# A change to a kernel

A Trainium2 kernel in Tile. Each change is traced through the code before it is run; then its result is given, and at the end why.

## The inputs

From the reference program:

~~~python
D_MODEL = 1024
BATCH = 1
SEQ = 2048
DEPTH = 1
DEC_BATCH = 1
DEC_SEQ = 32
PAST_LEN = 1024
CHUNK = 64
SB_HEADS = 8
SB_HEAD_DIM = 64
SB_WIDTH = SB_HEADS * SB_HEAD_DIM
SB_BLOCK = 128
RW_HEADS = 8
RW_HEAD_DIM = 64
RW_WIDTH = RW_HEADS * RW_HEAD_DIM
DECAY_LORA = 64
AAA_LORA = 64
GATE_LORA = 160
RW_SHIFT_WIDTH = 3 * RW_WIDTH + DECAY_LORA + AAA_LORA + GATE_LORA
PROJ_WIDTH = 3 * SB_WIDTH + RW_SHIFT_WIDTH
FFN_HIDDEN = -(-8 * D_MODEL // (3 * 256)) * 256
RMS_EPS = 1e-6
GN_EPS = 64e-5
DECAY_SCALE = math.exp(-0.5)
kernel_name = 'hybrid_stickbreak_rwkv7_stream_step'
_drawn_inputs = setup_inputs
def setup_inputs(seed: int = 0) -> dict:
    key = jax.random.key(seed)
    ks = jax.random.split(key, 26)
    nrm = lambda i, shape, scale: scale * jax.random.normal(ks[i], shape, jnp.float32)
    L = DEPTH
    return {
        'x_prompt': nrm(0, (BATCH, SEQ, D_MODEL), 1.0),
        'x_sample': nrm(1, (DEC_BATCH, DEC_SEQ, D_MODEL), 1.0),
        'cache_k': nrm(2, (L, DEC_BATCH, PAST_LEN, SB_HEADS, SB_HEAD_DIM), 1.0),
        'cache_v': nrm(3, (L, DEC_BATCH, PAST_LEN, SB_HEADS, SB_HEAD_DIM), 1.0),
        'state_wkv': nrm(4, (L, DEC_BATCH, RW_HEADS, RW_HEAD_DIM, RW_HEAD_DIM), 0.3),
        'state_shift': nrm(5, (L, DEC_BATCH, 1, RW_SHIFT_WIDTH), 1.0),
        'norm_mix_g': 1.0 + nrm(6, (L, D_MODEL), 0.02),
        'w_in': nrm(7, (L, D_MODEL, PROJ_WIDTH), D_MODEL ** -0.5),
        'mu_shift': jax.random.uniform(ks[8], (L, RW_SHIFT_WIDTH), jnp.float32),
        'w0': nrm(9, (L, RW_WIDTH), 0.5),
        'w_decay_up': nrm(10, (L, DECAY_LORA, RW_WIDTH), 0.1 * DECAY_LORA ** -0.5),
        'a0': nrm(11, (L, RW_WIDTH), 0.1),
        'w_aaa_up': nrm(12, (L, AAA_LORA, RW_WIDTH), 0.1 * AAA_LORA ** -0.5),
        'w_gate_up': nrm(13, (L, GATE_LORA, RW_WIDTH), GATE_LORA ** -0.5),
        'k_k': 0.85 + nrm(14, (L, RW_WIDTH), 0.02),
        'k_a': 1.0 + nrm(15, (L, RW_WIDTH), 0.02),
        'r_k': nrm(16, (L, RW_HEADS, RW_HEAD_DIM), 0.1),
        'ln_x_w': 1.0 + nrm(17, (L, RW_WIDTH), 0.02),
        'ln_x_b': nrm(18, (L, RW_WIDTH), 0.02),
        'w_out': nrm(19, (L, D_MODEL, D_MODEL), D_MODEL ** -0.5),
        'norm_ffn_g': 1.0 + nrm(20, (L, D_MODEL), 0.02),
        'w_gate': nrm(21, (L, D_MODEL, FFN_HIDDEN), D_MODEL ** -0.5),
        'w_up': nrm(22, (L, D_MODEL, FFN_HIDDEN), D_MODEL ** -0.5),
        'w_down': nrm(23, (L, FFN_HIDDEN, D_MODEL), FFN_HIDDEN ** -0.5),
        'norm_final_g': 1.0 + nrm(24, (D_MODEL,), 0.02),
    }
def setup_inputs(seed=0):
    import zlib
    import numpy as np
    out = dict(_drawn_inputs(seed))
    spreads = {}
    factors = {'w_decay_up': 5.176,
     'k_k': 64.0,
     'k_a': 2.72,
     'ln_x_w': 8.0,
     'ln_x_b': 8.0,
     'norm_ffn_g': 4.481,
     'norm_final_g': 8.138,
     'cache_k': 3.085}
    for name, (base, spread) in spreads.items():
        noise = np.random.default_rng([zlib.crc32(name.encode()), seed]).standard_normal(out[name].shape)
        drawn = base * np.exp(spread * noise) if base else spread * noise
        out[name] = jnp.asarray(drawn.astype(out[name].dtype))
    for name, factor in factors.items():
        out[name] = (out[name] * factor).astype(out[name].dtype)
    return out
~~~

## The kernel

This version passes the check below. Parts that the changes do not touch are left out, as marked.

~~~python
import math
from contextlib import ExitStack, contextmanager
import concourse.bass as bass
import concourse.tile as tile
from concourse import mybir
from concourse.masks import make_identity
from concourse._compat import with_exitstack
F32 = mybir.dt.float32
F32R = mybir.dt.float32r
AF = mybir.ActivationFunctionType
ALU = mybir.AluOpType
AX = mybir.AxisListType
PSUM = bass.MemoryType.PSUM
DRAM = bass.MemoryType.DRAM
P = 128
D = 1024
KT = D // P
# ... lines 18 to 21 left out
H = 8
# ... lines 23 to 27 left out
CH = 64
NCH = TP // CH
MX = 768
# ... lines 31 to 42 left out
def kernel_body(ctx: ExitStack, tc: tile.TileContext, x_prompt, x_sample, cache_k, cache_v,
                            state_wkv, state_shift, norm_mix_g, w_in, mu_shift, w0, w_decay_up, a0,
                            w_aaa_up, w_gate_up, k_k, k_a, r_k, ln_x_w, ln_x_b, w_out, norm_ffn_g,
                            w_gate, w_up, w_down, norm_final_g,
# ... lines 47 to 49 left out
    PE, ACT, DVE, POOL, SP = nc.tensor, nc.scalar, nc.vector, nc.gpsimd, nc.sync
# ... lines 51 to 68 left out
    mixT_d = dp.tile([D, TT], F32, name="mixT_d")
    x1_d = dp.tile([1408, D], F32, name="x1_d")
    h2_d = dp.tile([TT - 1408, D], F32, name="h2_d")
    bc_d = {(g, i): dp.tile([384, 512], F32, name=f"bc{g}{i}_d") for g in (1, 2) for i in range(7)}
    const = ctx.enter_context(tc.tile_pool(name="const", bufs=1))
    ident = const.tile([P, P], F32, name="ident")
    make_identity(nc, ident)
    neghalf = const.tile([P, H], F32, name="neghalf")
    POOL.memset(neghalf, -0.5)
# ... lines 78 to 80 left out
    POOL.tensor_copy(identr, ident)
# ... lines 82 to 89 left out
    def split(hi, lo, src, eng=None):
        ACT.copy(hi, src)
        (eng or DVE).tensor_tensor(lo, src, f32(hi), ALU.subtract)
    def rms_rstd(pool, ss, n, scale):
        r = pool.tile([P, 1], F32, tag="rstd", name="rstd", bufs=6)
        POOL.tensor_scalar(ss[:n], ss[:n], scale, 1e-6, ALU.mult, ALU.add)
        POOL.tensor_tensor(r[:n], ss[:n], neghalf[:n, 0:1], ALU.pow)
        return r
    with tc.tile_pool(name="pa0", bufs=1) as pe, tc.tile_pool(name="pa1", bufs=1) as pa, \
            tc.tile_pool(name="pa2", bufs=2) as pb, tc.tile_pool(name="pa3", bufs=1, side="right") as pr, \
            tc.tile_pool(name="psA", bufs=5, space=PSUM) as psA, \
            tc.tile_pool(name="psT", bufs=3, space=PSUM) as psT:
        def r4(name):
            return pe.tile([P, D], F32, tag="r4", name=name, bufs=2)
        def x4(name):
            return pr.tile([P, D], F32, tag="x", name=name, bufs=4)
        gb = pe.tile([P, D], F32, name="gb")
        xready = {}
        def prep_x(sb, T0, ti, n):
            xt = x4("xt")
            SP.dma_start(xt[:n], xP[T0 + ti * P:T0 + ti * P + n, :] if n == P else xS)
            ss = pb.tile([P, 1], F32, tag="ss", name="ss", bufs=6)
            junk = pe.tile([P, D], mybir.dt.bfloat16, tag="junk", name="junk", bufs=1)
            ACT.activation(junk[:n], xt[:n], AF.Square, accum_out=ss[:n])
            xready[sb, ti] = (xt, rms_rstd(pb, ss, n, 1.0 / D), n)
        def norm_x(sb, ti):
            xt, rstd, n = xready[sb, ti]
            if rstd is not None:
                DVE.scalar_tensor_tensor(xt[:n], xt[:n], rstd[:n], gb[:n], ALU.mult, ALU.mult)
                xready[sb, ti] = (xt, None, n)
            return xt
        for ti in range(2):
            prep_x(0, 0, ti, P)
            if ti == 1:
                SP.dma_start(gb, norm_mix_g.to_broadcast([P, D]))
        rows = r4("prow")[:, 0:P]
        DVE.memset(rows, 0.0)
        R_MU, R_ST, R_W0, R_A0, R_KK, R_KA, R_RK, R_PV, R_VE = 0, 15, 30, 34, 38, 42, 46, 50, 64
        cols = pe.tile([P, P], F32, name="pcols")
        def load_rows():
# ... lines 130 to 133 left out
            for r0, src in ((R_W0, w0[0]), (R_A0, a0[0]), (R_KK, k_k[0]), (R_KA, k_a[0]),
                            (R_RK, r_k[0].rearrange("h d -> (h d)"))):
                SP.dma_start(rows[r0:r0 + 4, :], src.rearrange("(r p) -> r p", p=P))
        def load_cols():
            pcol = psT.tile([P, 512], F32, tag="tr", name="pcol")
            PE.transpose(pcol[:, 0:P], rows, ident)
            DVE.tensor_copy(cols, pcol[:, 0:P])
        def col(r):
            return cols[:, r:r + 1]
# ... lines 143 to 145 left out
        DVE.memset(shs, 0.0)
        prevc = pa.tile([P, 15], F32, name="prevc")
        DVE.memset(prevc, 0.0)
        mneg = pe.tile([P, MX + 2], F32, tag="df", name="mneg")[:, 0:P]
        POOL.memset(mneg, NEG)
        POOL.affine_select(mneg, mneg, [[1, P]], ALU.is_ge, 0.0, base=0, channel_multiplier=-1)
        POOL.tensor_copy(mnegr, mneg)
        for j in range(4):
            POOL.tensor_copy(mnegs[32 * j:32 * j + 32, :], mneg[0:32, 0:32])
        m64 = pe.tile([P, MX], mybir.dt.bfloat16, name="m64")
        mA = pe.tile([P, P], F32, name="mA")
        POOL.memset(mA, 1.0)
        for r in (0, 64):
            POOL.affine_select(mA[r:r + 64, 0:64], mA[r:r + 64, 0:64], [[1, 64]], ALU.is_gt, 0.0,
                               base=0, channel_multiplier=-1)
            POOL.affine_select(mA[r:r + 64, 64:128], mA[r:r + 64, 64:128], [[1, 64]], ALU.is_ge, 0.0,
# ... lines 162 to 172 stand in the diff
        wdec = pe.tile([P, 512], F32R, name="wdec")
        waaa = pe.tile([P, 512], F32R, name="waaa")
        wlow = pe.tile([P, 512], F32R, name="wlow")
        def low_rank_weights():
            for wt, src, r in ((wdec, w_decay_up[0], 0), (waaa, w_aaa_up[0], 64)):
                raw = r4("rawl")
                SP.dma_start(raw[0:64, 0:512], src)
                SP.dma_start(raw[64:128, 0:512], src)
                ACT.copy(wt, raw[:, 0:512])
                DVE.tensor_tensor(wlow[r:r + 64], raw[r:r + 64, 0:512], f32(wt[r:r + 64]), ALU.subtract)
        order = [("dwda", 0, W3 + 1536, P), ("dg", 0, W3 + 1664, P), ("dg2", 0, W3 + 1792, 32)]
        for c in range(4):
            for nm, base in (("k", W3 + 512), ("r", W3), ("q", 0), ("v", W3 + 1024), ("ka", 512), ("va", 1024)):
                order.append((nm, c, base + c * P, P))
        NG = len(order)
        early = [x for x in order if x[0] in ("dwda", "dg", "dg2", "k", "r", "v")]
# ... lines 189 to 213 left out
        def defer(n, fn):
            later.append([n, fn])
# ... lines 216 to 221 left out
        def superblock(sb, T0, NTILE):
            NP = NTILE * P
            NT = NP + (TS if sb == 0 else 0)
            WT = NP + (CH if sb == 0 else 0)
            NC = WT // CH
# ... lines 227 to 230 left out
            hh = pa.tile([P, KT, MX], F32R, tag="hh", name=f"hh{sb}")
            hl = pa.tile([P, KT, MX], F32R, tag="hl", name=f"hl{sb}")
            todo = list(enumerate(tiles))
            ahead = [2, 3] if sb == 0 else []
            def need(cols_):
                while todo and todo[0][1][0] < cols_:
                    ti, (t0, n) = todo.pop(0)
                    if (sb, ti) not in xready:
                        prep_x(sb, T0, ti, n)
                    xt = norm_x(sb, ti)
                    xready.pop((sb, ti))
                    if ti + 4 < len(tiles):
                        ahead.append(ti + 4)
                    for q in range(2):
                        pt = psT.tile([P, 4, P], F32, tag="tr", name="pt")
                        for k in range(4):
                            kt = 4 * q + k
                            PE.transpose(pt[:, k, 0:n], xt[:n, kt * P:(kt + 1) * P], ident[:n, :n])
# ... lines 249 to 252 left out
                while ahead:
                    ti = ahead.pop(0)
                    if (sb, ti) not in xready and ti in [t[0] for t in todo]:
                        prep_x(sb, T0, ti, tiles[ti][1])
            def tok_major(dst, src, copy):
                for q0 in range(0, len(tiles), 4):
                    pt = psT.tile([P, 4, P], F32, tag="tr", name="ptok")
                    m = min(q0 + 4, NTILE) - q0
                    for ti in range(q0, min(q0 + 4, len(tiles))):
                        t0, n = tiles[ti]
                        PE.transpose(pt[0:n, ti - q0, :], src[:, t0:t0 + n], ident)
# ... lines 264 to 267 left out
            def colgroup(w, wd, evac):
                wh, wl = w
                for si, (s0, s1) in enumerate(slices):
                    need(s1)
                    if sb == 0 and si == 1 and not later:
                        load_cols()
                    ps = psA.tile([P, 512], F32, tag="mm", name="mm")
                    i = 0
                    for a_, b_ in ((wh, hh), (wl, hh), (wh, hl)):
                        for kt in range(KT):
                            PE.matmul(ps[0:wd, 0:s1 - s0], a_[:, kt, 0:wd], b_[:, kt, s0:s1],
                                      start=i == 0, stop=i == 3 * KT - 1)
                            i += 1
                    evac(ps, s0, s1)
            def shift_group(w, ri, wd, dst):
                xp = pe.tile([P, MX + 2], F32, tag="xp", name="xp", bufs=2)
                ACT.copy(xp[0:wd, 0:1], prevc[0:wd, ri:ri + 1])
                def evac(ps, s0, s1):
                    e = min(s1, NP)
                    ACT.copy(xp[0:wd, 1 + s0:1 + e], ps[0:wd, 0:e - s0])
                    if s1 > NP:
                        ACT.copy(xp[0:wd, NP + 2:NP + 2 + TS], ps[0:wd, NP - s0:s1 - s0])
# ... lines 290 to 293 left out
                df = pe.tile([P, MX + 2], F32, tag="df", name="df")
# ... lines 295 to 297 left out
                DVE.scalar_tensor_tensor(dst[0:wd, 0:NP], df[0:wd, 0:NP], mu, xp[0:wd, 1:NP + 1],
                                         ALU.mult, ALU.add)
                if sb == 0:
                    ACT.copy(shs[0:wd, ri:ri + 1], xp[0:wd, NP + 1 + TS:NP + 2 + TS])
                    DVE.scalar_tensor_tensor(dst[0:wd, NP:NT], df[0:wd, NP + 1:NP + 1 + TS], mu,
                                             xp[0:wd, NP + 2:NP + 2 + TS], ALU.mult, ALU.add)
            def c3(t):
                return t[:, 0:WT].rearrange("p (c t) -> p c t", t=CH)
            def chunk_dst(dram_fn, j0, n, src):
                np_ = min(j0 + n, NCP) - j0
                if np_ > 0:
                    SP.dma_start(dram_fn(ch0 + j0, np_), src(0, np_))
                if j0 + n > NCP:
                    SP.dma_start(dram_fn(NCH, 1), src(n - 1, 1))
            thst = pe.tile([P, MX], F32R, tag="thst", name="thst")
            dast = pe.tile([P, MX], F32R, tag="dast", name="dast")
            sgt = pe.tile([P, 2, MX], F32R, tag="KB", name="sgt")
            sgh, sgl = sgt[:, 0], sgt[:, 1]
            sg2 = pe.tile([P, 2, MX], F32R, tag="QR", name="sg2")[0:96, 0]
            bon = pa.tile([P, 6, H], F32, tag="bon", name="bon", bufs=2)
            live = {}
            def g_dwda(w, c):
                dwda = pe.tile([P, MX], F32, tag="t_a", name="dwda")
                shift_group(w, 12, P, dwda)
                th = pe.tile([P, MX], F32, tag="t_b", name="th")
# ... lines 323 to 328 left out
            def g_dg(w, c):
                dg = pe.tile([P, MX], F32, tag="av", name="dg")
# ... lines 331 to 333 left out
            def g_dg2(w, c):
                dg2 = pe.tile([P, MX], F32, tag="kk", name="dg2")
# ... lines 336 to 339 left out
                wgt = pr.tile([P, 2, MX], F32R, tag="hl6", name="wgt", bufs=1).rearrange("p a b -> p (a b)")
                wg = [wgt[:, i * 512:(i + 1) * 512] for i in range(3)]
                raw = r4("rawg")
# ... lines 343 to 348 left out
                def gate():
                    for ti, (t0, n) in enumerate(tiles):
                        ps = psA.tile([P, 512], F32, tag="mm", name="gps")
                        for i, (a_, b_) in enumerate(((sgh, wg[0]), (sgl, wg[0]), (sgh, wg[1]),
                                                      (sg2, wg[2][0:96]))):
                            PE.matmul(ps[0:n], a_[:, t0:t0 + n], b_, start=i == 0, stop=i == 3)
                        gg = x4("gg0")
                        ACT.copy(gg[0:n, 0:512], ps[0:n])
                        tk = T0 + t0 if n == P else TP
                        SP.dma_start(g_d[tk:tk + n], gg[0:n, 0:512])
                defer(2, gate)
            def g_k(w, c):
                cs0 = c * P
                kr = pe.tile([P, MX], F32, tag="kr", name="kr")
                live["kr"] = kr
                shift_group(w, 4 + c, P, kr)
                def stage1():
                    sg = pe.tile([P, MX], F32, tag="t_a", name="sg")
                    av = pe.tile([P, MX], F32, tag="av", name="av")
                    for (s0, s1) in slices:
                        both = [(psA.tile([P, 512], F32, tag="mm", name="lora"), *x) for x in
                                ((wdec, thst, sg, R_W0, 0), (waaa, dast, av, R_A0, 64))]
                        for ps, wt, st, dst, r0, r in both:
                            PE.matmul(ps[:, 0:s1 - s0], wt[:, cs0:cs0 + P], st[:, s0:s1], start=True, stop=False)
                        for ps, wt, st, dst, r0, r in both:
                            PE.matmul(ps[:, 0:s1 - s0], wlow[r:r + 64, cs0:cs0 + P], st[r:r + 64, s0:s1],
                                      start=False, stop=True)
                        for ps, wt, st, dst, r0, r in both:
                            ACT.activation(dst[:, s0:s1], ps[:, 0:s1 - s0], AF.Sigmoid, bias=col(r0 + c))
                    if sb == 0:
                        for t in (kr, sg, av):
                            POOL.memset(t[:, NT:WT], 0.0)
                    cs = pe.tile([P, MX], F32, tag="t_b", name="cs")
                    DVE.tensor_tensor_scan(cs[:, 0:WT], m64[:, 0:WT], sg[:, 0:WT], 0.0, ALU.mult, ALU.add)
                    tmp = pe.tile([P, MX], F32, tag="t_a", name="tmp")
                    ACT.activation(tmp[:, 0:WT], kr[:, 0:WT], AF.Square, scale=col(R_KK + c))
                    defer(1, lambda: stage2(av, cs, tmp))
                def stage2(av, cs, tmp):
                    E65 = pe.tile([P, 12, 65], F32, tag="E65", name="E65")
                    Em = pe.tile([P, MX], F32, tag="Em", name="Em")
                    POOL.memset(E65[:, :, 0:1], 1.0)
                    ACT.activation(E65[:, 0:NC, 1:65], c3(cs), AF.Exp, scale=-DS)
                    ACT.activation(Em[:, 0:WT], cs[:, 0:WT], AF.Exp, scale=DS)
                    for e in range(2):
# ... lines 393 to 412 stand in the diff
                    POOL.tensor_tensor(QR[:, 0:NC, 64:128], c3(rr), E65[:, 0:NC, 1:65], ALU.mult)
                    POOL.tensor_tensor(kk[:, 0:WT], kk[:, 0:WT], av[:, 0:WT], ALU.mult)
                    POOL.tensor_tensor(KB[:, 0:NC, 64:128], c3(kk), c3(Em), ALU.mult)
                    DVE.tensor_scalar(av[:, 0:WT], av[:, 0:WT], -1.0, col(R_KA + c), ALU.add, ALU.mult)
                    DVE.scalar_tensor_tensor(kr[:, 0:WT], av[:, 0:WT], 1.0, kr[:, 0:WT], ALU.add, ALU.mult)
                    POOL.tensor_tensor(KB[:, 0:NC, 0:64], c3(kr), c3(Em), ALU.mult)
                    DVE.scalar_tensor_tensor(rr[:, 0:WT], rr[:, 0:WT], col(R_RK + c), kr[:, 0:WT],
                                             ALU.mult, ALU.mult)
                    chunk_dst(lambda a, m: QR_d[a:a + m, c].rearrange("j p t -> p j t"), 0, NC,
                              lambda o, m: QR[:, o:o + m, :])
                    defer(3, lambda: scores(rr, KB, QR))
                def scores(rr, KB, QR):
                    psb = psT.tile([P, 512], F32, tag="tr", name="psb")
                    for ti, (t0, n) in enumerate(tiles):
                        PE.matmul(psb[0:n, 2 * ti:2 * ti + 2], rr[:, t0:t0 + n], bones2, start=True, stop=True)
                    ACT.copy(bon[:, 0:NTILE, 2 * c:2 * c + 2],
                                    psb[:, 0:2 * NTILE].rearrange("p (t h) -> p t h", h=2))
                    if sb == 0:
                        ACT.copy(bon[0:TS, NTILE, 2 * c:2 * c + 2], psb[0:TS, 2 * NTILE:2 * NTILE + 2])
                    for j0 in range(0, NC, 4):
                        nj = min(4, NC - j0)
                        pt = psT.tile([P, 4, P], F32, tag="tr", name="ptk")
                        for j in range(nj):
                            PE.transpose(pt[:, j, :], KB[:, j0 + j, :], ident)
# ... lines 437 to 440 left out
                        a4 = r4("a4").rearrange("p (j e t) -> p j e t", j=4, e=2)
                        pss = [psA.tile([P, 4, P], F32, tag="mm", name=f"a4ps{e}") for e in range(2)]
                        for j in range(nj):
                            for e, ps in enumerate(pss):
                                PE.matmul(ps[:, j, :], KB[64 * e:64 * e + 64, j0 + j, :],
                                          QR[64 * e:64 * e + 64, j0 + j, :], start=True, stop=True)
                        for e, ps in enumerate(pss):
                            DVE.tensor_tensor(a4[:, 0:nj, e, :], ps[:, 0:nj, :],
                                              mA.unsqueeze(1).to_broadcast([P, nj, P]), ALU.mult)
# ... lines 450 to 453 left out
                defer(1, stage1)
            def g_r(w, c):
                rr = pe.tile([P, MX], F32, tag="rr", name="rr")
                live["rr"] = rr
                shift_group(w, c, P, rr)
                if sb == 0:
                    POOL.memset(rr[:, NT:WT], 0.0)
            def inverse(c):
# ... lines 462 to 473 left out
                def part(i0, i1):
                    for i in range(i0, i1):
# ... lines 476 to 478 left out
                        DVE.tensor_tensor(tv, At[0:n, i, i + 1:32].unsqueeze(2).to_broadcast([n, m, i + 1]),
                                          Ti[0:n, i, 0:i + 1].unsqueeze(1).to_broadcast([n, m, i + 1]), ALU.mult)
# ... lines 481 to 491 left out
                for k, (i0, i1) in enumerate((i, min(i + w_, 31)) for i in range(0, 31, w_)):
                    defer(k + 1, lambda i0=i0, i1=i1: part(i0, i1))
            def g_v(w, c):
                cs0 = c * P
                vx = pr.tile([P, MX], F32, tag="qf", name="vx", bufs=2)
# ... lines 497 to 505 left out
                defer(1, fin)
                if c == 3:
                    defer(4 if sb == 2 else 5, outputs)
                    if sb == 2:
                        defer(2, last_rows)
            def outputs():
                ln = x4("ln")
                SP.dma_start(ln[:, 0:512], ln_x_w.to_broadcast([P, 512]))
                SP.dma_start(ln[:, 512:1024], ln_x_b.to_broadcast([P, 512]))
                lnw, lnb = ln[:, 0:512], ln[:, 512:1024]
                def load(ti, t0, n):
# ... lines 517 to 520 left out
                    defer(1, lambda: work(t, ti, tk, n))
                def work(t, ti, tk, n):
                    gg, vv = t[0:n, 0:512], t[0:n, 512:1024]
                    v3 = vv.rearrange("p (h d) -> p h d", d=HD)
                    DVE.tensor_tensor(v3, v3, bon[0:n, ti, :].unsqueeze(2).to_broadcast([n, H, HD]), ALU.mult)
                    DVE.tensor_tensor(vv, vv, lnb[0:n], ALU.add)
                    POOL.tensor_tensor(vv, vv, gg, ALU.mult)
                    DVE.tensor_tensor(gg, gg, lnw[0:n], ALU.mult)
                    defer(1, lambda: store(t, tk, n))
# ... lines 530 to 532 left out
                for ti, (t0, n) in enumerate(tiles):
                    defer(ti + 1, lambda ti=ti, t0=t0, n=n: load(ti, t0, n))
            def g_qk(w, c, dst, keep):
                qf = pr.tile([P, MX], F32, tag="qf", name="qf", bufs=2)
                qhl = pr.tile([P, 2, MX], F32R, tag="hl6", name="qhl", bufs=1)
                qh, ql = qhl[:, 0], qhl[:, 1]
                def evac(ps, s0, s1):
                    ACT.copy(qf[:, s0:s1], ps[:, 0:s1 - s0])
                    ACT.copy(qh[:, s0:s1], ps[:, 0:s1 - s0])
                    DVE.tensor_tensor(ql[:, s0:s1], ps[:, 0:s1 - s0], f32(qh[:, s0:s1]), ALU.subtract)
# ... lines 543 to 551 left out
            def g_ka(w, c):
# ... lines 553 to 560 left out
                defer(1, fin)
            def g_va(w, c):
                vq = pr.tile([P, MX], F32, tag="qf", name="vq", bufs=2)
                def evac(ps, s0, s1):
                    ACT.copy(vq[:, s0:s1], ps[:, 0:s1 - s0])
                colgroup(w, P, evac)
                dv = pr.tile([P, 2, MX], F32, tag="hl6", name="dv", bufs=1)[:, 0]
# ... lines 568 to 576 left out
                def fin():
# ... lines 578 to 585 left out
                    for q0 in range(0, NTILE, 4):
                        pt = psT.tile([P, 4, P], F32, tag="tr", name="pdv")
                        m = min(q0 + 4, NTILE) - q0
                        for i in range(m):
                            PE.transpose(pt[:, i, :], dv[:, (q0 + i) * P:(q0 + i + 1) * P], ident)
                        vs = r4("vs").bitcast(F32R).rearrange("p (j h e) -> p j h e", j=4, h=2)
# ... lines 592 to 595 left out
                defer(1, fin)
            handlers = dict(dwda=g_dwda, dg=g_dg, dg2=g_dg2, k=g_k, r=g_r, q=g_q, v=g_v, ka=g_ka, va=g_va)
            for g in range(NG):
# ... lines 599 to 605 left out
                nm, c, _, _ = orders[sb][g]
                n0 = list(later)
                handlers[nm](loaded.pop(i), c)
                run_deferred(n0)
                load_raw(i + 4)
        def last_rows():
            for sh, dst in ((shp, prompt_shift), (shs, sample_shift)):
                pt = psT.tile([P, 512], F32, tag="tr", name="ptsh")
                PE.transpose(pt[0:15, 0:P], sh, ident)
# ... lines 615 to 654 left out
    def wo_rows(psum, w, ops, xt, n, dst):
        mh, ml = ops
        ps = psum.tile([P, 512], F32, tag="mo", name="mo")
        for j, (a_, b_) in enumerate(((mh, w[0]), (mh, w[1]), (ml, w[0]))):
            for kt in range(KT):
                PE.matmul(ps[0:n], a_[:, kt, 0:n], b_[:, kt, :], start=j + kt == 0, stop=j == 2 and kt == KT - 1)
            yield 1.7
        DVE.tensor_tensor(dst, ps[0:n], xt[:n], ALU.add)
    with tc.tile_pool(reuse_waits="tile", name="bp", bufs=6) as bp, \
            tc.tile_pool(reuse_waits="tile", name="bk", bufs=6) as bk, \
            tc.tile_pool(reuse_waits="tile", name="bq", bufs=3) as bq, \
            tc.tile_pool(reuse_waits="tile", name="br", bufs=2) as br, \
            tc.tile_pool(reuse_waits="tile", name="psZ", bufs=3, space=PSUM) as psZ, \
            tc.tile_pool(reuse_waits="tile", name="psW", bufs=2, space=PSUM) as psW, \
            tc.tile_pool(reuse_waits="tile", name="psO", bufs=1, space=PSUM) as psO, \
            tc.tile_pool(reuse_waits="tile", name="psR", bufs=1, space=PSUM) as psR, \
            tc.tile_pool(reuse_waits="tile", name="psX", bufs=1, space=PSUM) as psX:
        NB, LAG, LAG2, LOOK, RW = 12, 4, 2, 8, PAST + TS + 1
        def stick(z, R, n, before):
            ACT.activation(R[:, 0:n], z[:, 0:n], AF.Sigmoid, scale=-0.125)
            rv = R[:, 0:n][:, ::-1]
            DVE.tensor_tensor_scan(rv, rv, z[:, 0:n], before, ALU.mult, ALU.bypass)
        def s_stick(z, R, b, k0, n):
# ... lines 678 to 680 left out
            DVE.tensor_tensor_scan(rv, rv, rv, R[:, k0 + n:k0 + n + 1], ALU.mult, ALU.bypass)
            POOL.tensor_tensor(b[:, 0:n], b[:, 0:n], R[:, k0 + 1:k0 + n + 1], ALU.mult)
# ... lines 683 to 705 left out
        def scores(h, qg, kc, j):
# ... lines 707 to 710 left out
            PE.matmul(z[:, 0:n], state[h, qg][:, 0, js], k[:, 0:n], start=True, stop=False)
            PE.matmul(z[:, 0:n], state[h, qg][:, 1, js], k[:, 0:n], start=False, stop=kc != qg)
            if kc == qg:
                PE.matmul(z[:, n - P:n], identr, mnegr, start=False, stop=True)
# ... lines 715 to 717 left out
        def turn(h, qg, kc, kb):
            j0 = kb if kc == qg else 0
            pt = psW.tile([P, 512], F32, tag="wt", name="wt")
            for j in range(j0, 4):
                PE.transpose(pt[:, j * P:(j + 1) * P], state[h, qg, kc, j][:, kb * P:(kb + 1) * P], ident)
# ... lines 723 to 727 left out
        def values(h, qg, kc, kb):
# ... lines 729 to 731 left out
            if kc == qg and kb == 0:
                state[h, qg, "o"] = psO.tile([P, 512], F32, tag="av", name="av")
            av = state[h, qg, "o"]
            PE.matmul(av[:, c0:], v[:, kb, :], wh[:, c0:], start=kc == qg and kb == 0, stop=False)
            PE.matmul(av[:, c0:], v[:, kb, :], wl[:, c0:], start=False, stop=kc == 0 and kb == 3)
            if kc == 0 and kb == 3:
                ob = bq.tile([64, 512], F32, tag="ob", name="ob", bufs=1)
                oT = bq.tile([64, 512], F32, tag="oT", name="oT", bufs=2)
                for j in range(4):
                    ACT.activation(ob[:, j * P:(j + 1) * P], av[64:128, j * P:(j + 1) * P], AF.Identity,
                                   bias=state[h, "ve"][:, 4 * qg + j:4 * qg + j + 1])
                DVE.tensor_tensor(oT, av[0:64, :], ob, ALU.add)
# ... lines 744 to 771 left out
        def s_turn(kc, e):
            n = TS if kc == 2 else 512
            pt = psW.tile([P, 512], F32, tag="wt", name="wts")
            for k0 in range(0, n, P):
                m = min(P, n)
                PE.transpose(pt[0:m, k0:k0 + P], state["b", kc, e][:, k0:k0 + m], ident)
# ... lines 778 to 781 left out
        def s_values(kc, e):
            n = TS if kc == 2 else 512
            if kc == 2 and e == 0:
                av = psO.tile([P, 512], F32, tag="av", name="avs")
                state["o"] = av
                PE.matmul(av[0:64, 0:H * TS], vTs[:, 0:HD], zr.to_broadcast([TS, H * TS]), start=True, stop=False)
            av, wT = state["o"], state["w", kc, e]
            for k0 in range(0, n, P):
                m = min(P, n)
                for c in range(4):
                    h = 2 * c + e
                    vv = vTs[:, h * HD:(h + 1) * HD] if kc == 2 else state["ck", kc][:, k0 // P, h * HD:(h + 1) * HD]
                    PE.matmul(av[0:64, h * TS:(h + 1) * TS], vv, wT[0:m, k0 + 32 * c:k0 + 32 * c + 32],
                              start=False, stop=kc == 0 and k0 == 384 and e == 1 and c == 3)
            if kc == 0 and e == 1:
                os_ = bq.tile([64, 512], F32, tag="oT", name="os", bufs=2)
                ACT.copy(os_[:, 0:256], av[0:64, 0:256])
                SP.dma_start(mixT_d[0:512, TP:TT].rearrange("(h d) q -> d h q", d=HD),
                             os_[:, 0:256].rearrange("d (h q) -> d h q", q=TS))
        done = dict(values=0, rows=0)
# ... lines 802 to 844 left out
        def normalise(Yt, t0, n):
# ... lines 846 to 850 left out
            st = br.tile([P, 2, H], F32, tag="lnst", name="lnst")
            DVE.tensor_reduce(st[0:n, 0], y3, AX.X, ALU.add)
            DVE.scalar_tensor_tensor(y3, st[0:n, 0].unsqueeze(2).to_broadcast([n, H, HD]), -1.0 / HD, y3,
                                     ALU.mult, ALU.add)
# ... lines 855 to 857 left out
            DVE.tensor_reduce(st[0:n, 1], sq[0:n].rearrange("p (h d) -> p h d", d=HD), AX.X, ALU.add)
            POOL.tensor_scalar(st[0:n, 1], st[0:n, 1], 1.0 / HD, 64e-5, ALU.mult, ALU.add)
            POOL.tensor_tensor(st[0:n, 1], st[0:n, 1], neghalf[0:n], ALU.pow)
            yield
            DVE.tensor_tensor(y3, y3, st[0:n, 1].unsqueeze(2).to_broadcast([n, H, HD]), ALU.mult)
            eng = DVE if t0 == TP - P else POOL
            eng.tensor_tensor(Yt[0:n], Yt[0:n], gl[0:n], ALU.mult)
            eng.tensor_tensor(Yt[0:n], Yt[0:n], ge[0:n], ALU.add)
# ... lines 866 to 868 left out
            for c in range(4):
                PE.transpose(pt[:, c, 0:n], Yt[0:n, c * P:(c + 1) * P], ident[0:n, 0:n])
# ... lines 871 to 875 left out
        def recurrence():
            up_ = slice(64, 128)
            def final_state(S, dst):
                pt = psR.tile([P, 512], F32, tag="rw", name="sft")
                for h in range(H):
                    PE.transpose(pt[0:64, h * 64:(h + 1) * 64], S[up_, h * 64:(h + 1) * 64], ident[up_, up_])
# ... lines 882 to 911 left out
            def merge1(c):
# ... lines 913 to 917 left out
                for h in range(H):
                    PE.matmul(mp[96:128, h * 32:(h + 1) * 32], AB[64:96, h, 32:64], T1[64:96, h, :],
# ... lines 920 to 922 left out
            def merge2(c):
# ... lines 924 to 927 left out
                for h in range(H):
                    PE.matmul(xp_[64:96, h * 32:(h + 1) * 32], M[96:128, h, :], TTt[96:128, h, 32:64],
# ... lines 930 to 938 left out
            sv_ = br.tile([64, H, 64], F32, tag="Us", name="s0")
            SP.dma_start(sv_, state_wkv[0, 0].rearrange("h v n -> v h n"))
            pt = psR.tile([P, 512], F32, tag="rw", name="s0t")
            for h in range(H):
                PE.transpose(pt[0:64, h * 64:(h + 1) * 64], sv_[:, h, :], ident[0:64, 0:64])
# ... lines 944 to 951 left out
            for ci, ch in enumerate(seq):
# ... lines 953 to 956 left out
                for h, hs in heads:
                    PE.matmul(up[up_, hs], QA[:, h, 0:64], VST[:, hs], start=True, stop=True)
# ... lines 959 to 966 left out
                for h, hs in heads:
                    PE.matmul(sp_[up_, hs], TTt[up_, h, :], Us[up_, hs], start=True, stop=True)
# ... lines 969 to 975 left out
                for h, hs in heads:
                    PE.matmul(np_[up_, hs], KBt[:, hs], VS[:, hs], start=True, stop=True)
# ... lines 978 to 981 left out
                DVE.tensor_tensor(Sn[up_], np_[up_], VST[up_], ALU.add)
                s3 = Sn[up_].rearrange("p (h v) -> p h v", h=H)
                DVE.tensor_tensor(s3, s3, PC[up_, ch, :].unsqueeze(2).to_broadcast([64, H, 64]), ALU.mult)
# ... lines 985 to 988 left out
                for h, hs in heads:
                    PE.matmul(yp[e:e + 64, hs], QA[:, h, 64:128], VST[:, hs], start=h == 0, stop=False)
                for h, hs in heads:
                    PE.matmul(yp[e:e + 64, hs], AB[up_, h, 64:128], VS[up_, hs], start=False, stop=h == H - 1)
# ... lines 993 to 1042 left out
    with tc.tile_pool(reuse_waits="tile", name="c1", bufs=1) as cp, tc.tile_pool(reuse_waits="tile", name="psM", bufs=6, space=PSUM) as psM, \
            tc.tile_pool(reuse_waits="tile", name="psC", bufs=2, space=PSUM) as psT:
        bops = {nm: tuple(cp.tile([P, 4, HM], F32R, tag=f"{nm}{l}", name=f"{nm}{l}") for l in "hl") for nm in OPS}
        def row2(name):
            return cp.tile([P, D], F32, tag="row", name=name, bufs=3)
        def row_stats(src, n, junk):
            ss = cp.tile([P, 1], F32, tag="ss", name="ss", bufs=4)
            ACT.activation(junk[:n], src, AF.Square, accum_out=ss[:n])
            return rms_rstd(cp, ss, n, 1.0 / D)
        def to_columns(nm, o, m, src):
            pt = psT.tile([P, 4, P], F32, tag="tr", name="pt")
            for k in range(4):
                PE.transpose(pt[:, k, 0:m], src[:, k * P:(k + 1) * P], ident[:m, :m])
            h_, l_ = bops[nm]
            split(h_[:, :, o:o + m], l_[:, :, o:o + m], pt[:, :, 0:m])
        def first_columns(c):
# ... lines 1059 to 1064 left out
            src = dict(b11=ra[:m, lo], t1=rb[:m, lo], t2=rc[:m, lo], t3=rc[:m, hi], b21=ra[:m, hi], b22=rb[:m, hi],
                       t4=ra[:m, hi])
            DVE.tensor_tensor(src["t3"], rb[:m, hi], rb[:m, lo], ALU.subtract)
            DVE.tensor_tensor(src["t1"], rb[:m, lo], ra[:m, lo], ALU.subtract)
            DVE.tensor_tensor(src["t2"], rb[:m, hi], rb[:m, lo], ALU.subtract)
            for nm in OPS:
                if nm == "t4":
                    DVE.tensor_tensor(src[nm], ra[:m, hi], rc[:m, lo], ALU.subtract)
                to_columns(nm, o, m, src[nm])
# ... lines 1074 to 1077 left out
        with tc.tile_pool(reuse_waits="tile", name="co", bufs=2) as co:
            gb = co.tile([P, D], F32, name="gb", bufs=1)
            SP.dma_start(gb, norm_ffn_g.to_broadcast([P, D]))
# ... lines 1081 to 1088 left out
            for at, (t0, n, i, dhs) in enumerate(tiles):
                ops = wo_load(wpool, t0, n)
                if i is not None:
                    x1s[0, i] = cp.tile([P, D], F32, tag="x1", name="x1", bufs=6)
# ... lines 1093 to 1095 left out
                    for _ in wo_rows(psM, w[dh], ops, xt, n, xt[:n] if i is None else x1s[0, i][:n, cs]):
                        pass
                    if i is None:
                        SP.dma_start(x1_d[t0:t0 + n, cs], xt)
                for _ in range(2):
                    next(ws, None)
                if i is not None:
                    xt = row2("h2")
                    rstd = row_stats(x1s[0, i][:n], n, xt)
                    DVE.scalar_tensor_tensor(xt[:n], x1s[0, i][:n], rstd[:n], gb[:n], ALU.mult, ALU.mult)
                    SP.dma_start(h2_d[t0 - groups[0][0]:t0 - groups[0][0] + n], xt[:n])
                if at in ready:
                    first_columns(ready[at])
        wstack.close()
        with tc.tile_pool(reuse_waits="tile", name="cw", bufs=5, side="right") as cw, \
                tc.tile_pool(reuse_waits="tile", name="cf", bufs=2) as cf:
            gains, raws, hid = {}, {}, {}
# ... lines 1113 to 1120 stand in the diff
                    else:
                        SP.dma_start(raw, src[0, :, j * P:(j + 1) * P].rearrange("(k p) c -> p k c", p=P))
            def prepare(g, c):
                t0, n = groups[g]
                half, o = n // 2, c * P
                m = min(P, half - o)
                ra, rb, rc = row2("ha"), row2("hb"), row2("hc")
                for r, t in ((ra, t0 + o), (rb, t0 + half + o)):
                    SP.dma_start(r[:m], x1_d[t:t + m])
                    rstd = row_stats(r[:m], m, rc)
                    DVE.scalar_tensor_tensor(r[:m], r[:m], rstd[:m], gains["g"][:m], ALU.mult, ALU.mult)
                lo, hi = slice(0, 512), slice(512, 1024)
                t4 = cw.tile([P, 4, P], F32, tag="s", name="t4", bufs=3).rearrange("p a b -> p (a b)")
                DVE.tensor_tensor(rc[:m, hi], rb[:m, hi], rb[:m, lo], ALU.subtract)
                DVE.tensor_tensor(rb[:m, lo], rb[:m, lo], ra[:m, lo], ALU.subtract)
                DVE.tensor_tensor(rc[:m, lo], rb[:m, hi], rb[:m, lo], ALU.subtract)
                DVE.tensor_tensor(t4[:m], ra[:m, hi], rc[:m, lo], ALU.subtract)
# ... lines 1138 to 1148 left out
            def weights(j):
                u, g = raws.pop(("u", j)), raws.pop(("g", j))
                a11, a12, a21, a22 = u[:, 0:4], u[:, 4:8], g[:, 0:4], g[:, 4:8]
                def s(nm, x, y, op):
                    t = cw.tile([P, 4, P], F32, tag="s", name=nm, bufs=3)
# ... lines 1154 to 1160 left out
                s1 = s("s1", a21, a22, ALU.add)
                yield halves(a11, DVE)
                s2 = s("s2", s1, a11, ALU.subtract)
                yield halves(s2, DVE)
                yield halves(s1, POOL)
                yield halves(s("s3", a11, a21, ALU.subtract), POOL)
                yield halves(a12, POOL)
                yield halves(s("s4", a12, s2, ALU.subtract), POOL)
                yield halves(a22, POOL)
            def hidden(g, j):
                n = groups[g][1] // 2
                left = weights(j)
                q1, u2, u3, u4 = (cf.tile([P, HM], F32, tag=nm, name=nm, bufs=1)[:, 0:n] for nm in ("q1", "u2", "u3", "u4"))
                def product(nm):
                    ps = psM.tile([P, 512], F32, tag="mo", name="p" + nm)[:, 0:n]
                    (wh, wl), (bh, bl) = next(left), bops[nm]
                    i = 0
                    for a_, b_ in ((wh, bh), (wl, bh), (wh, bl)):
                        for k in range(4):
                            PE.matmul(ps, a_[:, k, :], b_[:, k, 0:n], start=i == 0, stop=i == 11)
                            i += 1
                    return ps
                def halve(cs, gate, up):
                    ACT.activation(gate, gate, AF.Silu)
                    DVE.tensor_tensor(up, up, gate, ALU.mult)
# ... lines 1186 to 1188 left out
                DVE.tensor_tensor(u2, product("t2"), q1, ALU.add)
                yield
                p5 = product("t1")
                DVE.tensor_tensor(u4, p5, u2, ALU.add)
                yield
                DVE.tensor_tensor(u3, product("t3"), u2, ALU.add)
                DVE.tensor_tensor(u2, p5, u3, ALU.add)
                yield
                c11 = product("b21")
                DVE.tensor_tensor(c11, c11, q1, ALU.add)
                dh = cf.tile([P, D], F32R, tag="dh", name="dh")
                dl = cf.tile([P, D], F32R, tag="dl", name="dl")
# ... lines 1201 to 1206 left out
                DVE.tensor_tensor(c12, c12, u4, ALU.add)
                halve(slice(n, 2 * n), u2, c12)
                yield
                DVE.tensor_tensor(u3, product("t4"), u3, ALU.add)
                halve(slice(0, n), u3, c11)
            def down(g, js):
                last = js[-1] == NJ - 1
                for i, (t0, n) in enumerate(row_tiles(g)):
                    x1 = x1s[g, i]
                    for dh in range(2):
                        ds_ = slice(dh * 512, dh * 512 + 512)
                        ps = psM.tile([P, 512], F32, tag="mo", name="dn")
                        k = 0
                        for j in js:
                            hh, hl, wh, wl = hid[g, j]
                            for a_, b_ in ((hh, wh), (hl, wh), (hh, wl)):
                                PE.matmul(ps[0:n], a_[:, i * P:i * P + n], b_[:, ds_],
                                          start=k == 0, stop=k == 3 * len(js) - 1)
                                k += 1
                        DVE.tensor_tensor(x1[:n, ds_], x1[:n, ds_], ps[0:n], ALU.add)
                    if last:
                        yt = row2("yt")
                        rstd = row_stats(x1[:n], n, yt)
                        DVE.scalar_tensor_tensor(yt[:n], x1[:n], rstd[:n], gains["g"][:n], ALU.mult, ALU.mult)
                        SP.dma_start(yP[t0:t0 + n, :] if n == P else yS, yt[:n])
                        if g + 1 < len(groups) and i < len(row_tiles(g + 1)):
                            fetch_x1(g + 1, i)
            def fetch_x1(g, i):
                x1 = x1s[g, i] = cp.tile([P, D], F32, tag="x1", name="x1", bufs=6)
# ... lines 1236 to 1243 stand in the diff
                    steps = hidden(g, j)
# ... lines 1245 to 1250 stand in the diff
                        if more and j == NJ - 1:
# ... lines 1252 to 1257 stand in the diff
                        prepare(g + 1, j // 4 - 1)
                    if more and j == 15:
                        gain(norm_final_g.unsqueeze(0).to_broadcast([P, D]))
                if more:
                    for i in range(3, 7):
                        next_columns(g + 1, i)
                down(g, (NJ - 2, NJ - 1))
_INS = ("x_prompt", "x_sample", "cache_k", "cache_v", "state_wkv", "state_shift", "norm_mix_g", "w_in", "mu_shift",
        "w0", "w_decay_up", "a0", "w_aaa_up", "w_gate_up", "k_k", "k_a", "r_k", "ln_x_w", "ln_x_b", "w_out",
        "norm_ffn_g", "w_gate", "w_up", "w_down", "norm_final_g")
_OUTS = ((1, TP, D), (1, TS, D), (1, 1, TP, H, HD), (1, 1, TP, H, HD), (1, 1, H, HD, HD), (1, 1, 1, RWW),
         (1, 1, TS, H, HD), (1, 1, TS, H, HD), (1, 1, H, HD, HD), (1, 1, 1, RWW))
def kernel(**inputs):
    import numpy as _np
    import concourse.bacc as _bacc
    from concourse.bass_utils import run_bass_kernel_spmd as _run
# ... lines 1274 to 1285 left out
~~~

## The check

Each version is built for the chip and then run in the instruction-level simulator with its race detector on. The run must end, and the outputs must be finite and agree with the reference within bounds. A version can fail by a data race, a semaphore race, a deadlock, NaN or inf, wrong values, a read of memory that it has not written, or a refusal by the build. The simulator fills memory that was never written with NaN and refuses most reads of bytes that still belong to an earlier tile. Tile gives a tile its slot at its first write; tiles of one tag take their slots in the order in which the code first writes them, while other ready work may be reordered; a deadlock over slots is found when the kernel is built. The race detector takes semaphore waits and drains, with what follows from them, as order. Queue order serves between TensorE's matmuls and transposes, except in the row-tile case below; on another engine it does not order a compute instruction's write after an earlier compute instruction's read, whatever the distance. It also counts as data races, when nothing orders them, two engines on one PSUM bank and 32-partition quadrant, reads included; two matmuls from different row tiles of one tiling mode into one bank and quadrant; and two Pool instructions in which different Q7 cores both read or both write the same 16 partitions, the cores being counted from each operand's start partition. A wait on an engine's compute instruction covers its earlier compute instructions. Most reads of SBUF or PSUM bytes last written under another tensor's name are refused, padding included.

## Change 1, to the kernel above

~~~diff
--- before.py
+++ after.py
@@ -162,11 +162,18 @@
                                base=0, channel_multiplier=-1)
         DVE.memset(m64, 1.0)
         DVE.memset(m64.rearrange("p (c t) -> p c t", t=CH)[:, :, 0:1], 0.0)
-        bones = pe.tile([P, P], F32, name="bones")
-        DVE.memset(bones, 0.0)
-        DVE.memset(bones[0:64, 0:64], 1.0)
-        DVE.memset(bones[64:128, 64:128], 1.0)
-        bones2 = pe.tile([P, 2], F32, name="bones2")
+        selh = pe.tile([12, P], F32, name="selh")
+        POOL.memset(selh, 1.0)
+        bones2 = pe.tile([P, 8], F32, name="bones2")
+        bones2, selt = bones2[:, 0:2], bones2[0:12, 2:8]
+        sel = r4("sel")[0:12]
+        blk, odd = sel[:, 0:12].rearrange("r (t e) -> r t e", e=2), sel[:, 16:18]
+        POOL.memset(blk, 1.0)
+        POOL.affine_select(blk, blk, [[-2, 6], [-1, 2]], ALU.is_equal, 0.0, base=0, channel_multiplier=1)
+        DVE.tensor_reduce(selt, blk, AX.X, ALU.add)
+        DVE.tensor_reduce(odd, blk.rearrange("r t e -> r e t"), AX.X, ALU.add)
+        s2 = selh.rearrange("r (e c) -> r e c", e=2)
+        DVE.tensor_tensor(s2, s2, odd.unsqueeze(2).to_broadcast([12, 2, 64]), ALU.mult)
         DVE.memset(bones2, 0.0)
         DVE.memset(bones2[0:64, 0:1], 1.0)
         DVE.memset(bones2[64:128, 1:2], 1.0)
@@ -393,20 +400,33 @@
                         POOL.tensor_copy(PC[64:128, ch0:ch0 + NCP, 2 * c + e], E65[64 * e:64 * e + 64, 0:NCP, 64])
                         if sb == 0:
                             POOL.tensor_copy(PC[64:128, NCH:NCH + 1, 2 * c + e], E65[64 * e:64 * e + 64, NCP:NC, 64])
-                    nrm = pe.tile([P, MX], F32, tag="t_b", name="nrm")
+                    nt = (WT + P - 1) // P
+                    ps = psT.tile([P, 512], F32, tag="tr", name="nps")
+                    st = pe.tile([P, MX], F32, tag="t_b", name="st")[:, 0:12]
+                    if WT % P:
+                        POOL.memset(st, 1.0)
+                    for ti in range(nt):
+                        n = min(P, WT - ti * P)
+                        PE.matmul(ps[0:n, 2 * ti:2 * ti + 2], tmp[:, ti * P:ti * P + n], bones2, start=True, stop=True)
+                    DVE.tensor_scalar_max(st[:, 0:2 * (WT // P)], ps[:, 0:2 * (WT // P)], 1e-24)
+                    if WT % P:
+                        DVE.tensor_scalar_max(st[0:WT % P, 2 * nt - 2:2 * nt], ps[0:WT % P, 2 * nt - 2:2 * nt], 1e-24)
+                    POOL.tensor_tensor(st, st, neghalf[:, 0:1].to_broadcast([P, 12]), ALU.pow)
+                    defer(1, lambda: stage3(av, E65, Em, st))
+                def stage3(av, E65, Em, st):
+                    rr = live["rr"]
+                    kk = pe.tile([P, MX], F32, tag="kk", name="kk")
+                    pn = psT.tile([P, 512], F32, tag="tr", name="pn")
+                    PE.transpose(pn[0:12, 0:P], st, ident)
+                    rn = pe.tile([P, MX], F32, tag="t_b", name="rn")[0:12]
+                    DVE.tensor_tensor(rn.rearrange("r (t n) -> r t n", n=P), pn[0:12, 0:P].unsqueeze(1).to_broadcast([12, 6, P]),
+                                      selt.unsqueeze(2).to_broadcast([12, 6, P]), ALU.mult)
                     for s0 in range(0, WT, 512):
                         s1 = min(s0 + 512, WT)
-                        ps = psA.tile([P, 512], F32, tag="mm", name="nps")
-                        PE.matmul(ps[:, 0:s1 - s0], bones, tmp[:, s0:s1], start=True, stop=True)
-                        ACT.activation(nrm[:, s0:s1], ps[:, 0:s1 - s0], AF.Sqrt)
-                    POOL.tensor_scalar_max(nrm[:, 0:WT], nrm[:, 0:WT], 1e-12)
-                    DVE.reciprocal(nrm[:, 0:WT], nrm[:, 0:WT])
-                    defer(1, lambda: stage3(av, E65, Em, nrm))
-                def stage3(av, E65, Em, nrm):
-                    rr = live["rr"]
-                    kk = pe.tile([P, MX], F32, tag="kk", name="kk")
-                    DVE.scalar_tensor_tensor(kk[:, 0:WT], kr[:, 0:WT], col(R_KK + c), nrm[:, 0:WT],
-                                             ALU.mult, ALU.mult)
+                        ps = psA.tile([P, 512], F32, tag="mm", name="nbc")
+                        PE.matmul(ps[:, 0:s1 - s0], selh, rn[:, s0:s1], start=True, stop=True)
+                        DVE.scalar_tensor_tensor(kk[:, s0:s1], kr[:, s0:s1], col(R_KK + c), ps[:, 0:s1 - s0],
+                                                 ALU.mult, ALU.mult)
                     KB = pe.tile([P, 12, P], F32, tag="KB", name="KB")
                     QR = pe.tile([P, 12, P], F32, tag="QR", name="QR")
                     POOL.tensor_tensor(QR[:, 0:NC, 0:64], c3(kk), E65[:, 0:NC, 0:64], ALU.mult)
@@ -1113,8 +1133,9 @@
             def gain(src):
                 g = gains["g"] = cf.tile([P, D], F32, tag="g", name="g", bufs=1)
                 SP.dma_start(g, src)
-            def load_raws(j):
-                for nm, src in (("u", w_up), ("g", w_gate), ("d", w_down)):
+            def load_raws(j, names="gud"):
+                for nm in names:
+                    src = dict(u=w_up, g=w_gate, d=w_down)[nm]
                     raws[nm, j] = raw = cw.tile([P, KT, P], F32, tag="raw", name="raw" + nm, bufs=RAW)
                     if nm == "d":
                         SP.dma_start(raw.rearrange("p k c -> p (k c)"), src[0, j * P:(j + 1) * P, :])
@@ -1236,8 +1257,7 @@
                 t = groups[g][0] + i * P
                 SP.dma_start(x1, x1_d[t:t + P])
             NJ = FF // P
-            load_raws(0)
-            gain(norm_ffn_g.to_broadcast([P, D]))
+            load_raws(0, "gu")
             for g in range(len(groups)):
                 more = g + 1 < len(groups)
                 for j in range(NJ):
@@ -1245,6 +1265,8 @@
                     with priority(tc, -200 if g + j == 0 else 0):
                         for _ in range(3):
                             next(steps)
+                    if g + j == 0:
+                        load_raws(0, "d")
                     if j and j % 2 == 0:
                         down(g, (j - 2, j - 1))
                     for i, _ in enumerate(steps):
@@ -1252,6 +1274,8 @@
                             next_columns(g + 1, i)
                     if j < NJ - 1 or more:
                         load_raws((j + 1) % NJ)
+                    if g + j == 0:
+                        gain(norm_ffn_g.to_broadcast([P, D]))
                     if more and j == 1 and g:
                         gain(norm_ffn_g.to_broadcast([P, D]))
                     if more and j in (4, 8, 12):
~~~

### Trace

**Step 1. The hunks.**
- H1: `bones` is removed. New are `selh` [12,128] and `bones2` widened to [128,8], with `selt` in columns 2:8. Scratch `sel` comes from tag `r4` (bufs 2), with views `blk` and `odd`.
- H2: the norm is rebuilt. `nps` and `pn` use psT tag `tr`, `st` and `rn` use tag `t_b`, and `nbc` uses psA tag `mm`. There is a conditional memset of `st`, a Pool `pow` on `st`, and `kk` is now written per slice.
- H3: `load_raws` takes `names`, default order "gud" where it was u, g, d (tag `raw`).
- H4: the first load is "gu" only, and the first `gain` is removed.
- H5: `load_raws(0, "d")` follows three steps of `hidden(0, 0)`.
- H6: `gain(norm_ffn_g...)` runs at the end of trip g = j = 0.

**Step 2. H1 constants.** `blk` is memset to 1. The select keeps 1 where r − 2t − e = 0, so row r = 2t + e holds a single 1.
- `selt[r,t]` sums over e and is 1 for t = r//2.
- `odd[r,e]` sums over t and is 1 for e = r%2.
- `selh[r, e*64+c]` becomes `odd[r,e]`.

Does `DVE.memset(bones2, 0.0)` erase `selt`? The name is rebound by `bones2, selt = bones2[:, 0:2], bones2[0:12, 2:8]`, so the memset covers columns 0:2 only. Columns 2:8 are read only as `selt`, rows 0:12, which the reduce wrote. `sel` is read at columns 0:12 and 16:18, each after its write. All operands of the added instructions are in SBUF and start at partition 0.

**Step 3. Slot of `sel`.** `rows` (`r4("prow")`) is first written earlier and holds one `r4` slot until `load_cols`. `sel` takes the other slot. Its last reader is the multiply into `s2`, which depends only on constants, so the slot frees for `rawl` without a cycle.

**Step 4. Width per superblock.** `WT = NP + (CH if sb == 0 else 0)` and `NP = NTILE * P`. The calls to `superblock` are left out, but the printed lines bound them.
- The prompt has 2048/128 = 16 tiles, spread over sb = 0, 1, 2 (`bc_d` aside, `sb == 2` triggers `last_rows`).
- Tiles of width `MX = 768` give WT ≤ 768. For sb 0, NTILE·128 + 64 ≤ 768 gives NTILE ≤ 5. For sb 1 and 2, NTILE ≤ 6.
- The maximum is 5 + 6 + 6 = 17 against 16 needed, so the split is (5,5,6), (5,6,5) or (4,6,6).

In the first two splits one superblock has WT = 640, with WT % P = 0 and nt = 5. In the third, sb 0 has WT = 576.

**Step 5. Who writes `st` before `pow` reads it?** The read is `POOL.tensor_tensor(st, st, neghalf[:, 0:1].to_broadcast([P, 12]), ALU.pow)`, over all 12 columns.

| WT | nt | memset | columns written by `tensor_scalar_max` | coverage |
|---|---|---|---|---|
| 704 | 6 | yes | 0:10, then rows 0:64 of 10:12 | full |
| 576 | 5 | yes | 0:8, then rows 0:64 of 8:10 | full |
| 768 | 6 | no | 0:12 | full |
| 640 | 5 | no | 0:10 | 10:12 unwritten |

At WT = 640, `if WT % P:` is false and `st[:, 0:2 * (WT // P)]` stops at column 10. Columns 10:12 of the `t_b` slot were last written under the name `cs`, by the scan over `cs[:, 0:WT]`. The simulator refuses most reads of bytes that belong to an earlier tile. The values would otherwise be harmless: rows 10 and 11 of `pn` would be finite and land in `rn` block t = 5, beyond WT. The refusal does not depend on the values.

**Step 6. Which split holds?** The deciding calls are left out. The printed lines give indirect evidence.
- `bon` is [P, 6, H], and sb 0 writes index `NTILE`. This fits NTILE = 5 exactly and also admits 4.
- `defer(4 if sb == 2 else 5, outputs)` singles out sb 2. With tile counts including the sample tile, (5,6,5) gives 6, 6, 5, and `outputs` defers one load per tile. This matches a shorter last superblock, though the end of the phase could also explain it.
- (4,6,6) gives counts 5, 6, 6, and widths 576, 768, 768, which is the least even split.

Two of the three admissible splits reach the unwritten read, and the printed hints lean to them.

**Step 7. Tag `t_b` has one slot.** The write order is `cs`, `st`, `rn`. The readers of `cs` are the two Exp activations at the top of `stage2`, written before `st`, and neither needs `st`. `rn` needs `st` released. The last reader of `st` is the transpose into `pn`, written before `rn`'s write, and `pn` is a separate PSUM tile. The stage delays are unchanged from those `nrm` had. The chain runs forward without a cycle.

**Step 8. PSUM operands.**
- `nps` takes up to six matmuls with `start=True` into disjoint column pairs of one bank. The Trainium skill page "PSUM — Partial Sum Buffer" states that such a matmul clears bits and not data, and nothing accumulates here.
- All six contract over 128 rows, so no row tiles differ. VectorE reads only columns and rows that were written.
- The transpose has input [128,12], `ident` [128,128] and output [12,128] in fp32.
- The `rn` write and the `kk` write each take one tensor from PSUM, which the same page allows.
- `pow` runs on GpSimd with SBUF operands only, all starting at partition 0. Tile supplies the waits between memset, VectorE writes and `pow`.

**Step 9. Values.** `nps[tok, 2t+e]` is the sum of squares for head e. After the transpose, `rn[r, t*128+n] = rstd[n, r]·[t = r//2]`. The matmul `selh.T @ rn` picks r = 2t + e for channel half e, which is correct. max(ss, 1e-24)^−0.5 equals 1/max(√ss, 1e-12). In the padded columns `kr` is 0 and the factor is 1e12, so the product is 0 and finite. The removed Sqrt and reciprocal take the waits on `nrm` with them.

**Step 10. H3 to H6.** `weights(0)` pops u and g, both loaded. `raws["d", 0]` is loaded after three steps. Its consumer is in left-out lines, and `dh` and `dl` are allocated after the third yield, which agrees with that placement. `gains["g"]` is first read in the printed code by `prepare` at j = 4, and the gain is loaded at the end of j = 0. The value of `RAW` is left out, so the slot count for the new order cannot be summed. The loads still come one trip ahead.

**Step 11. Forecast.** The build-side checks of steps 3, 7 and 8 close, and the arithmetic agrees. The one fault found is the `pow` read of `st[:, 10:12]` in a five-tile superblock other than sb 0, where the memset is skipped. Given such a superblock it occurs on every schedule, at the first `stage2`. A pass needs the split (4,6,6). The forecast is a refused read of bytes still holding `cs`.

Verdict before the run: it reads memory that it has not written, or goes out of bounds (chance of passing: 17 in 100).

### Result

The version read memory that it had not written, or went out of bounds.

~~~text
RuntimeError: Attempt to read data for sbuf tensor st_6893 (id: 805) accessed memory that's potentially conflicting with
  - cs_6793 (line 388, id: 790)
~~~

## Trying a fix

Step 5 found this fault: `st_6893` is the tensor read, by `pow` over all 12 columns, and `cs_6793` (line 388) the earlier owner of the `t_b` bytes. A repair can write `st` wherever its columns are not all filled, so whenever `WT` is below `MX`.

~~~diff
--- before.py
+++ after.py
@@ -404,5 +404,5 @@
                     ps = psT.tile([P, 512], F32, tag="tr", name="nps")
                     st = pe.tile([P, MX], F32, tag="t_b", name="st")[:, 0:12]
-                    if WT % P:
+                    if WT < MX:
                         POOL.memset(st, 1.0)
                     for ti in range(nt):
~~~

At width 640 the memset now fills columns 10:12, so `pow` and the transpose read only bytes of `st`; widths 576 and 704 keep their memset, and 768 fills all 12 columns. No slot is added, and Tile orders the memset before the VectorE writes. The remaining risk lies beyond the first failing `stage2`: the later hunks, above all the new order of the `raw` loads, have not been exercised by the run. Chance of passing: 85 in 100.

The patched version passed the check.

The run confirms that filling `st` wherever `WT < MX` removes the refused read, and that the rest of the change, the new load order included, passes with it; the patched version was not run on a chip. The patch cures the fault: each byte that `pow` reads is now defined. It gives up no part of the change and adds one Pool memset per `stage2` at width 640. The printed code shows no second place to mend.

## Why change 1 failed

The rule: most reads of fixed width need a write under the same tensor's name on each of their bytes, whatever width the writes follow. It comes from the check's refusal of bytes that still belong to an earlier tile, here in the single `t_b` slot. Before the change, `nrm` was written and read over the same bounds, `0:WT`, so no stale column was reached.

A chip could be harmed only in a corner case (not run). The stale values are running sums of sigmoids. Finite powers of them meet `selt` zeros for blocks 0 to 4 and reach only `rn` columns 640:768, which are unread. A running sum that comes out as 0, with every sigmoid in it 0, would by arithmetic give inf, then inf × 0 = NaN in `rn` rows 10 and 11, which `selh.T @ rn` contracts over. The printed code does not exclude that, though the small scales of `w0` and `w_decay_up` in the inputs make it unlikely.

The trace in hindsight. Step 5 decided it, with its row for WT = 640. Steps 4 and 6 rested on the left-out calls to `superblock`. The result settles that doubt: widths 576, 768, 768 leave nothing unwritten, so a superblock with WT = 640 exists under the bounds of step 4. Whether the split is (5,5,6) or (5,6,5) stays open. The claim in step 5 that rows 10 and 11 of `pn` "would be finite" assumed nonzero `cs`, and was not run. Step 10 rested on the left-out `RAW` and the consumer of `raws["d", 0]`; the patched version keeps those lines and passes, which closes it. The last sentence of step 10 does not hold for `raws["d", 0]`, which `load_raws(0, "d")` now loads inside trip 0; the pass shows no harm from it.

To carry over. When a fixed-width read follows writes whose extent depends on a loop width, tabulate written against read rows and columns for every width the caller can pass. A fill guarded by "not a multiple of the tile" misses widths that are whole multiples but below the maximum.
